# Bidirectional SSD and Fourier mixer block with modulated gated feed-forward

A Trainium2 kernel in Tile, and a series of changes to it. Each change is traced through the code, then its result is given.

The first phase normalises and modulates 2048 tokens and 256 context tokens, projects them on TensorE with weights split into high and low `F32R` parts, and writes convolved, gated and Fourier-transformed results to DRAM scratch. `ada_steps`, the forward state scan and `fourier_steps` are generators or callbacks interleaved with the projection blocks. The second phase walks 16 chunks of 128 tokens from last to first: `chunk_a` loads a chunk and updates the backward state, `chunk_b` builds masked decay weights in `ab` and `w` and accumulates into `yT`, and `chunk_c` applies the output projection, norm and residual. The third phase runs a gated feed-forward over four blocks of 512 tokens. Tiles come from tagged pools with a fixed number of slots, and Tile derives the semaphore waits from each tile's reads and writes.

## The inputs

The reference program's inputs, by name, type and shape:

~~~text
x: float32 [1, 2048, 1024]
c: float32 [1, 1024]
ctx: float32 [1, 256, 1024]
c_ctx: float32 [1024]
w_ada: float32 [1, 1024, 6144]
b_ada: float32 [1, 6144]
g_pre_mix: float32 [1, 1024]
g_post_mix: float32 [1, 1024]
g_pre_ffn: float32 [1, 1024]
g_post_ffn: float32 [1, 1024]
w_in: float32 [1, 1024, 2840]
conv_w: float32 [1, 1792, 7]
conv_b: float32 [1, 1792]
dt_bias: float32 [1, 2, 12]
a_log: float32 [1, 2, 12]
d_skip: float32 [1, 12]
g_ssd: float32 [1, 768]
w_out: float32 [1, 1024, 1024]
w_gate: float32 [1, 1024, 2816]
w_up: float32 [1, 1024, 2816]
w_down: float32 [1, 2816, 1024]
~~~

## The kernel

This version passes the check below.

~~~python
import math
from contextlib import ExitStack
import numpy as np
import concourse.bass as bass
import concourse.tile as tile
from concourse import mybir
from concourse._compat import with_exitstack
F32 = mybir.dt.float32
F32R = mybir.dt.float32r
BF16 = mybir.dt.bfloat16
I32 = mybir.dt.int32
AF = mybir.ActivationFunctionType
ALU = mybir.AluOpType
PSUM = bass.MemoryType.PSUM
DRAM = bass.MemoryType.DRAM
P = 128
D = 1024
KD = D // P
SEQ = 2048
CTX = 256
NCH = SEQ // P
HALF = 1024
ROW = 64
UF0, Z0, X0, B0, C0, DT0 = 0, 256, 1024, 1792, 2304, 2816
XB, BB, CB, ZB = 6, 4, 4, 6
NH = 12
HD = 64
NG = 4
HPG = 3
GW = HPG * HD
DFF = 2816
NF = DFF // P
EPS = 1e-6
BIG = 3.0e38
def shape_constants():
    i = np.arange(P)
    le = (i[:, None] <= i[None, :]).astype(np.float32)
    ge = np.ascontiguousarray(le.T)
    ident = np.eye(P, dtype=np.float32)
    mask = [np.where(m > 0, np.float32(BIG), np.float32(-BIG)).astype(np.float32) for m in (le, ge)]
    fold = np.zeros((P, 24), np.float32)
    fold[:24] = np.eye(24)
    fold[24:48] = np.eye(24)
    dft1 = np.zeros((2, HD, 2, 2, HD))
    f = np.arange(HD)
    ang = 2 * np.pi * ((f[:, None] * f[None, :]) % HD) / HD
    s = 1.0 / math.sqrt(SEQ * HD)
    for g in range(2):
        dft1[g, :, 0, g, :] = np.cos(ang) * s
        dft1[g, :, 1, g, :] = -np.sin(ang) * s
    dft1 = dft1.reshape(P, 4 * HD).astype(np.float32)
    k_c = np.concatenate([ident, le, ge, mask[0], mask[1], fold, dft1], axis=1)
    n1 = np.arange(P)[:, None, None, None]
    p = np.arange(4)[None, :, None, None]
    q = np.arange(4)[None, None, :, None]
    l1 = np.arange(P)[None, None, None, :]
    a2 = 2 * np.pi * ((n1 * (16 * l1 + p + 4 * q)) % SEQ) / SEQ
    k_f = np.stack([np.cos(a2), np.sin(a2)], axis=3).astype(np.float32)
    return {"k_c": np.ascontiguousarray(k_c), "k_f": np.ascontiguousarray(k_f)}
@with_exitstack
def fourier_ssd_block(ctx, tc, a, dbg=None):
    nc = tc.nc
    V, S, G, T = nc.vector, nc.scalar, nc.gpsimd, nc.tensor
    dma = nc.sync.dma_start
    stop_after = (dbg or {}).get("stop")
    x_d = a["x"].rearrange("b t d -> (b t) d")
    ctx_d = a["ctx"].rearrange("b t d -> (b t) d")
    w_in = a["w_in"].rearrange("l (k p) c -> p (l k) c", p=P)
    w_ada = a["w_ada"].rearrange("l d c -> (l d) c")
    w_out = a["w_out"].rearrange("l d c -> (l d) c")
    w_gate = a["w_gate"].rearrange("l (k p) c -> p (l k) c", p=P)
    w_up = a["w_up"].rearrange("l (k p) c -> p (l k) c", p=P)
    w_down = a["w_down"].rearrange("l d c -> (l d) c")
    out_d = a["out"].rearrange("b t d -> (b t) d")
    cp = ctx.enter_context(tc.tile_pool(name="cp", bufs=1))
    dp = ctx.enter_context(tc.tile_pool(name="dp", bufs=1, space=DRAM))
    pm = ctx.enter_context(tc.tile_pool(name="pm", bufs=2, space=PSUM))
    px = {}
    ap = ctx.enter_context(tc.tile_pool(name="ap", bufs=6))
    wp = ctx.enter_context(tc.tile_pool(name="wp", bufs=2))
    def mm(tag="tx"):
        return (pm if tag == "mm" else px["p"]).tile([P, 2, 512], F32, tag=tag, name=tag)
    def act(dt, w=512):
        return ap.tile([P, KD, w], dt, tag="act", name="act")
    def scratch(name, shape):
        return dp.tile(shape, F32, tag=name, name=name)
    def wsplit(src, shape):
        raw = wp.tile(shape, F32, tag="raw", name="raw", bufs=4)
        dma(raw, src)
        hi = wp.tile(shape, F32R, tag="hi", name="hi")
        S.copy(hi, raw)
        lo = wp.tile(shape, F32R, tag="lo", name="lo")
        V.tensor_tensor(lo, raw, hi.bitcast(F32), op=ALU.subtract)
        return hi, lo
    def rsqrt_cols(pool, ssq, n, scale):
        ms = pool.tile([P, n], F32, tag="rq_ms", name="rq_ms")
        V.tensor_scalar(ms, ssq, scale, EPS, ALU.mult, ALU.add)
        ih = pool.tile([P, n], I32, tag="rq_ih", name="rq_ih")
        V.tensor_scalar(ih, ms.bitcast(I32), 1, None, ALU.logical_shift_right)
        yi = pool.tile([P, n], I32, tag="rq_yi", name="rq_yi")
        V.tensor_scalar(yi, ih, -1, 0x5F3759DF, ALU.mult, ALU.add)
        V.tensor_scalar(ms, ms, -0.5, None, ALU.mult)
        y = yi.bitcast(F32)
        for it in range(3):
            t = pool.tile([P, n], F32, tag="rq_t", name="rq_t")
            V.tensor_tensor(t, y, y, op=ALU.mult)
            V.tensor_tensor(t, t, ms, op=ALU.mult)
            yn = pool.tile([P, n], F32, tag="rq_y", name="rq_y")
            V.scalar_tensor_tensor(yn, t, 1.5, y, ALU.add, ALU.mult)
            y = yn
        return y
    kc = cp.tile([P, 5 * P + 24 + 256], F32, name="kc")
    nc.scalar.dma_start(kc, a["k_c"])
    ident = kc[:, 0:P]
    tri = (kc[:, P : 2 * P], kc[:, 2 * P : 3 * P])
    mask = kc[:, 3 * P : 5 * P].rearrange("p (d q) -> p d q", d=2)
    fold = kc[0:48, 5 * P : 5 * P + 24]
    dft1 = kc[:, 5 * P + 24 :]
    ones = cp.tile([P, P], F32, name="ones")
    V.memset(ones, 1.0)
    p1s = ExitStack()
    p1 = p1s.enter_context(tc.tile_pool(name="p1", bufs=2))
    px["p"] = p1s.enter_context(tc.tile_pool(name="px1", bufs=2, space=PSUM))
    crow = p1.tile([16, P], F32, tag="v", name="crow")
    dma(crow[0:8, :], a["c"].rearrange("b (k p) -> (b k) p", p=P))
    dma(crow[8:16, :], a["c_ctx"].rearrange("(k p) -> k p", p=P))
    S.activation(crow, crow, AF.Silu)
    pt = mm()
    T.transpose(pt[:, 0, 0:16], crow, ident[0:16, 0:16])
    ccol = cp.tile([P, 16], F32, name="ccol")
    V.tensor_copy(ccol, pt[:, 0, 0:16])
    ccol2 = ccol.rearrange("p (j k) -> p k j", j=2)
    vrow = p1.tile([28, P], F32, tag="v", name="vrow")
    nc.scalar.dma_start(vrow[0:8, :], a["g_pre_mix"].rearrange("l (k p) -> (l k) p", p=P))
    nc.scalar.dma_start(vrow[8:14, :], a["g_ssd"].rearrange("l (k p) -> (l k) p", p=P))
    nc.scalar.dma_start(vrow[14:28, :], a["conv_b"].rearrange("l (k p) -> (l k) p", p=P))
    pt = mm()
    T.transpose(pt[:, 0, 0:28], vrow, ident[0:28, 0:28])
    vcol = cp.tile([P, 28], F32, name="vcol")
    V.tensor_copy(vcol, pt[:, 0, 0:28])
    gpre, gssd, convb = vcol[:, 0:8], vcol[:, 8:14], vcol[:, 14:28]
    convw = cp.tile([P, 14, 7], F32, name="convw")
    nc.scalar.dma_start(convw, a["conv_w"].rearrange("l (j p) k -> p (l j) k", p=P))
    dtb = cp.tile([P, 24], F32, name="dtb")
    nc.scalar.dma_start(dtb, a["dt_bias"].rearrange("l d h -> (l d h)").partition_broadcast(P))
    aneg = cp.tile([P, 24], F32, name="aneg")
    nc.scalar.dma_start(aneg, a["a_log"].rearrange("l d h -> (l d h)").partition_broadcast(P))
    S.activation(aneg, aneg, AF.Exp)
    V.tensor_scalar(aneg, aneg, -1.0, None, ALU.mult)
    dsk = cp.tile([P, NH], F32, name="dsk")
    nc.scalar.dma_start(dsk, a["d_skip"].rearrange("l h -> (l h)").partition_broadcast(P))
    bada = ap.tile([2, 2 * D], F32, name="bada", tag="act")
    nc.scalar.dma_start(bada, a["b_ada"].rearrange("l c -> (l c)")[0 : 2 * D].partition_broadcast(2))
    pa = [mm(), mm()]
    for kb in range(KD):
        wa = ap.tile([P, 2 * D], F32, tag="act", name="wa")
        dma(wa, w_ada[kb * P : (kb + 1) * P, 0 : 2 * D])
        for n in range(4):
            T.matmul(pa[n // 2][0:2, n % 2, :], ccol2[:, kb, :], wa[:, n * 512 : (n + 1) * 512],
                     start=kb == 0, stop=kb == KD - 1)
    mrow = ap.tile([2, 2 * D], F32, name="mrow", tag="act")
    for i in range(2):
        V.tensor_tensor(mrow[:, i * D : (i + 1) * D], pa[i][0:2].rearrange("p a b -> p (a b)"),
                        bada[:, i * D : (i + 1) * D], op=ALU.add)
    pt = mm()
    for j in range(16):
        T.transpose(pt[:, 0, 2 * j : 2 * j + 2], mrow[:, j * P : (j + 1) * P], ident[0:2, 0:2])
    shc = cp.tile([P, 2, 8], F32, name="shc")
    scc = cp.tile([P, 2, 8], F32, name="scc")
    ptv = pt[:, 0, 0:32].rearrange("p (m k s) -> p m s k", m=2, s=2)
    for s in range(2):
        V.tensor_copy(shc[:, s, :], ptv[:, 0, s, :])
        V.scalar_tensor_tensor(scc[:, s, :], ptv[:, 1, s, :], 1.0, gpre, ALU.add, ALU.mult)
    mods_d = [scratch(f"mod{i}", [1, D]) for i in range(4)]
    def ada_steps():
        for i in range(4):
            acc = p1.tile([P, D], F32, tag="adacc", name="adacc", bufs=1)
            for kb in range(KD):
                wa = wp.tile([P, D], F32, tag="raw", name="adaw", bufs=4)
                dma(wa, w_ada[kb * P : (kb + 1) * P, (2 + i) * D : (3 + i) * D])
                if kb == 0:
                    S.activation(acc, wa, AF.Copy, scale=ccol[:, kb : kb + 1])
                else:
                    S.activation(wa, wa, AF.Copy, scale=ccol[:, kb : kb + 1])
                    G.tensor_tensor(acc, acc, wa, op=ALU.add)
                yield
            ps = mm()
            for n in range(2):
                T.matmul(ps[0:1, n, :], ones[:, 0:1], acc[:, n * 512 : (n + 1) * 512], start=True, stop=True)
            br = wp.tile([1, D], F32, tag="raw", name="br", bufs=4)
            dma(br, a["b_ada"][:, (2 + i) * D : (3 + i) * D])
            V.tensor_tensor(br, br, ps[0:1].rearrange("p a b -> p (a b)"), op=ALU.add)
            if i != 1:
                gr = wp.tile([1, D], F32, tag="raw", name="gr", bufs=4)
                dma(gr, a[{0: "g_post_mix", 2: "g_pre_ffn", 3: "g_post_ffn"}[i]])
                if i == 2:
                    V.scalar_tensor_tensor(br, br, 1.0, gr, ALU.add, ALU.mult)
                else:
                    V.tensor_tensor(br, br, gr, op=ALU.mult)
            dma(mods_d[i], br)
            yield
    def prep(pool, src, hi, lo, scol, shcol, psum=mm):
        n = len(src)
        w = n * P
        xt = []
        ssq = pool.tile([P, 4], F32, tag="ssq", name="ssq")
        for t in range(n):
            xx = pool.tile([P, D], F32, tag="xt", name="xt", bufs=4)
            dma(xx, src[t])
            xt.append(xx)
            jk = pool.tile([P, D], BF16, tag="v", name="junk")
            S.activation(jk, xx, AF.Square, accum_out=ssq[:, t : t + 1])
        rstd = rsqrt_cols(pool, ssq[:, 0:n], n, 1.0 / D)
        for t in range(n):
            V.tensor_scalar(xt[t], xt[t], rstd[:, t : t + 1], None, ALU.mult)
        for kp in range(KD // 2):
            ps = psum()
            for kk in range(2):
                k = 2 * kp + kk
                for t in range(n):
                    T.transpose(ps[:, kk, t * P : (t + 1) * P], xt[t][:, k * P : (k + 1) * P], ident)
            for kk in range(2):
                k = 2 * kp + kk
                v = pool.tile([P, 512], F32, tag="v", name="v")
                S.activation(v[:, 0:w], ps[:, kk, 0:w], AF.Identity, bias=shcol[:, k : k + 1], scale=scol[:, k : k + 1])
                V.tensor_copy(hi[:, k, 0:w], v[:, 0:w])
                V.tensor_tensor(lo[:, k, 0:w], v[:, 0:w], hi[:, k, 0:w].bitcast(F32), op=ALU.subtract)
    lda = cp.tile([P, NCH, 24], F32, name="lda")
    eacs = cp.tile([P, NCH, 24], F32, name="eacs")
    scs = cp.tile([P, NCH + 2, 24], F32, name="scs")
    hdec = cp.tile([P, NCH + 2, 24], F32, name="hdec")
    acs_d = [scratch(f"acsd{h}", [8 * 24, P]) for h in range(2)]
    xtok_d = [scratch(f"xtok{h}", [8 if h < 2 else 2, P, XB * P]) for h in range(3)]
    btok_d = [scratch(f"btok{h}", [8 if h < 2 else 2, P, BB * P]) for h in range(3)]
    bT_d = [scratch(f"bT{h}", [BB, P, HALF]) for h in range(2)]
    cT_d = [scratch(f"cT{h}", [CB, P, HALF]) for h in range(2)]
    szT_d = [scratch(f"szT{h}", [ZB, P, HALF]) for h in range(2)]
    ufT_d = [[scratch(f"ufT{h}{j}", [P, HALF]) for j in range(2)] for h in range(2)]
    fT_d = [scratch(f"fT{j}", [P, SEQ]) for j in range(2)]
    hin_d = [scratch(f"hin{c}", [P, NH * HD]) for c in range(NCH)]
    def project(w, acts):
        hi, lo = w
        ps = mm("mm")
        for i, (xh, xl, n) in enumerate(acts):
            for k in range(KD):
                for j, (wt, xx) in enumerate(((hi, xh), (hi, xl), (lo, xh))):
                    T.matmul(ps[:, i, 0:n], wt[:, k, :], xx[:, k, 0:n],
                             start=k == 0 and j == 0, stop=k == KD - 1 and j == 2)
        return ps.rearrange("p a b -> p (a b)")
    def dt_section(acts, sec):
        nch = 8 if sec < 2 else 2
        c0 = 8 * sec
        n24 = nch * 24
        raw = p1.tile([P, KD, 24], F32, tag="v", name="dtraw")
        dma(raw, w_in[:, :, DT0 : DT0 + 24])
        w48 = p1.tile([P, KD, 48], F32R, tag="w48", name="w48", bufs=1)
        S.copy(w48[:, :, 0:24], raw)
        V.tensor_tensor(w48[:, :, 24:48], raw, w48[:, :, 0:24].bitcast(F32), op=ALU.subtract)
        ps = mm()
        for i, (xh, xl, n) in enumerate(acts):
            for k in range(KD):
                full = (w48[:, k, :], xh[:, k, 0:n], 48)
                part = (w48[:, k, 0:24], xl[:, k, 0:n], 24)
                for j, (wt, xx, m) in enumerate((full, part) if k == 0 else (part, full)):
                    T.matmul(ps[0:m, i, 0:n], wt, xx, start=k == 0 and j == 0, stop=k == KD - 1 and j == 1)
        sb = p1.tile([48, HALF], F32, tag="tok", name="dt_sb")
        S.copy(sb[:, 0 : nch * P], ps[0:48].rearrange("p a b -> p (a b)")[:, 0 : nch * P])
        pt = mm()
        for t in range(nch):
            T.matmul(pt[:, 0, t * 24 : (t + 1) * 24], sb[:, t * P : (t + 1) * P], fold, start=True, stop=True)
        def tl(nm):
            return p1.tile([P, 192], F32, tag="dt_" + nm, name="dt_" + nm, bufs=1)[:, 0:n24]
        def b24(t):
            return t.unsqueeze(1).to_broadcast([P, nch, 24])
        def v3(t):
            return t.rearrange("p (c h) -> p c h", h=24)
        v, u, z, q = tl("v"), tl("u"), tl("z"), tl("q")
        V.tensor_tensor(v3(v), v3(pt[:, 0, 0:n24]), b24(dtb), op=ALU.add)
        V.scalar_tensor_tensor(u, v, -1.0, v, ALU.mult, ALU.max)
        S.activation(u, u, AF.Sigmoid, scale=-1.0)
        V.tensor_scalar(z, u, -1.0, 2.0, ALU.mult, ALU.add)
        V.reciprocal(z, z)
        V.tensor_tensor(z, u, z, op=ALU.mult)
        V.tensor_tensor(u, z, z, op=ALU.mult)
        V.tensor_scalar(q, u, 1.0 / 17, None, ALU.mult)
        for m in (15, 13, 11, 9, 7, 5, 3):
            V.scalar_tensor_tensor(q, q, 1.0 / m, u, ALU.add, ALU.mult)
        V.scalar_tensor_tensor(q, q, 1.0, z, ALU.add, ALU.mult)
        V.tensor_scalar(v, v, 0.0, None, ALU.max)
        dt = tl("z2")
        V.scalar_tensor_tensor(dt, q, 2.0, v, ALU.mult, ALU.add)
        da = tl("da")
        V.tensor_tensor(v3(da), v3(dt), b24(aneg), op=ALU.mult)
        ps = mm()
        for d in range(2):
            T.matmul(v3(ps[:, 0, 0:n24])[:, :, d * NH : (d + 1) * NH], tri[d], v3(da)[:, :, d * NH : (d + 1) * NH],
                     start=True, stop=True)
        T.matmul(ps[:, 1, 0:n24], ones, da, start=True, stop=True)
        ac = tl("q")
        V.tensor_copy(ac, ps[:, 0, 0:n24])
        V.tensor_tensor(z, ps[:, 1, 0:n24], ac, op=ALU.subtract)
        S.activation(z, z, AF.Exp)
        V.tensor_tensor(scs[:, c0 : c0 + nch, :].rearrange("p c h -> p (c h)"), z, dt, op=ALU.mult)
        S.activation(hdec[:, c0 : c0 + nch, :].rearrange("p c h -> p (c h)"), ps[:, 1, 0:n24], AF.Exp)
        if sec < 2:
            S.activation(eacs[:, c0 : c0 + nch, :].rearrange("p c h -> p (c h)"), ac, AF.Exp)
            V.tensor_scalar(u, dt, 1.2e-38, None, ALU.max)
            S.activation(u, u, AF.Ln)
            V.tensor_tensor(lda[:, c0 : c0 + nch, :].rearrange("p c h -> p (c h)"), u, ac, op=ALU.subtract)
            pt = mm()
            at = p1.tile([96, 2, P], F32, tag="v", name="dt_at")
            for i in range(2):
                T.transpose(pt[0:96, i, 0:P], ac[:, i * 96 : (i + 1) * 96], ident)
            V.tensor_copy(at, pt[0:96, :, 0:P])
            dma(acs_d[sec].rearrange("(i r) q -> r i q", i=2), at)
    def conv(ps, n, row, j):
        u = p1.tile([P, HALF], F32, tag="u", name="u")[:, 0:n]
        S.copy(u, ps[:, 0:n])
        acc = p1.tile([P, HALF], F32, tag="acc", name="acc")[:, 0:n]
        V.tensor_scalar(acc, u, convw[:, j, 3:4], convb[:, j : j + 1], ALU.mult, ALU.add)
        ur = u.rearrange("p (r c) -> p r c", c=row)
        ar = acc.rearrange("p (r c) -> p r c", c=row)
        for k in (2, 4, 1, 5, 0, 6):
            off = k - 3
            w = row - abs(off)
            o, i = max(0, -off), max(0, off)
            V.scalar_tensor_tensor(ar[:, :, o : o + w], ur[:, :, i : i + w], convw[:, j, k : k + 1],
                                   ar[:, :, o : o + w], ALU.mult, ALU.add)
        S.activation(acc, acc, AF.Silu)
        return acc
    def to_tokens(acc, n, dst, j):
        nt = n // P
        pt = mm()
        ptf = pt.rearrange("p a b -> p (a b)")
        for t in range(nt):
            T.transpose(ptf[:, t * P : (t + 1) * P], acc[:, t * P : (t + 1) * P], ident)
        st = p1.tile([P, HALF], F32, tag="tok", name="tok")[:, 0:n]
        S.copy(st, ptf[:, 0:n])
        dma(dst.rearrange("t p c -> p t c")[:, :, j * P : (j + 1) * P], st.rearrange("p (t c) -> p t c", c=P))
    def column_block(kind, j, sec, ps):
        n = CTX if sec == 2 else HALF
        row = CTX if sec == 2 else ROW
        if kind == "x":
            to_tokens(conv(ps, n, row, j), n, xtok_d[sec], j)
        elif kind == "B":
            acc = conv(ps, n, row, XB + j)
            to_tokens(acc, n, btok_d[sec], j)
            if sec < 2:
                dma(bT_d[sec][j], acc)
        elif kind == "C":
            dma(cT_d[sec][j], conv(ps, n, row, XB + BB + j))
        elif kind == "z":
            sz = p1.tile([P, HALF], F32, tag="tok", name="sz")
            S.activation(sz, ps, AF.Silu)
            dma(szT_d[sec][j], sz)
        elif kind == "u":
            uf = p1.tile([P, HALF], F32, tag="tok", name="uf")
            S.copy(uf, ps)
            dma(ufT_d[sec][j], uf)
    off = {"u": UF0, "z": Z0, "x": X0, "B": B0, "C": C0}
    def wide(ps):
        return ps[:, :, 0 : 2 * GW]
    def wide_sb(t):
        return t.rearrange("p (a b) -> p a b", a=2)
    def hb(t, n=HD):
        return t.unsqueeze(2).to_broadcast([P, t.shape[1], n])
    def heads(t):
        return t.rearrange("p (h e) -> p h e", e=HD)
    def chunk_state(pool, ci, d, xt, bt, h_prev, tag, nb=2, inplace=False):
        xd = pool.tile([P, NH * HD], F32, tag="xd", name="xd")
        V.tensor_tensor(heads(xd), heads(xt), hb(scs[:, ci, d * NH : (d + 1) * NH]), op=ALU.mult)
        ps = mm()
        for g in range(NG):
            T.matmul(ps[:, g // 2, (g % 2) * GW : (g % 2 + 1) * GW], bt[:, g * P : (g + 1) * P],
                     xd[:, g * GW : (g + 1) * GW], start=True, stop=True)
        h = h_prev if inplace else pool.tile([P, NH * HD], F32, tag=tag, name=tag, bufs=nb)
        if h_prev is None:
            V.tensor_copy(wide_sb(h), wide(ps))
        else:
            V.tensor_tensor(heads(h), heads(h_prev), hb(hdec[:, ci, d * NH : (d + 1) * NH]), op=ALU.mult)
            V.tensor_tensor(wide_sb(h), wide(ps), wide_sb(h), op=ALU.add)
        return h
    hstate = {"f": None, "b": None}
    hbfin_d = scratch("hbfin", [P, NH * HD])
    def load_tok(pool, c):
        sec, i = (2, c - NCH) if c >= NCH else divmod(c, 8)
        xt = pool.tile([P, NH * HD], F32, tag="l_x", name="l_x")
        dma(xt, xtok_d[sec][i])
        bt = pool.tile([P, BB * P], F32, tag="l_b", name="l_b")
        dma(bt, btok_d[sec][i])
        return xt, bt
    def scan_context():
        t16 = load_tok(p1, NCH)
        t17 = load_tok(p1, NCH + 1)
        hf = chunk_state(p1, NCH, 0, *t16, None, "h")
        hstate["f"] = chunk_state(p1, NCH + 1, 0, *t17, hf, "h")
        h = chunk_state(p1, NCH + 1, 1, *t17, None, "hc", 1)
        h = chunk_state(p1, NCH, 1, *t16, h, "hc", 1, True)
        dma(hbfin_d, h)
    def scan_forward(c):
        dma(hin_d[c], hstate["f"])
        if c < NCH - 1:
            hstate["f"] = chunk_state(p1, c, 0, *load_tok(p1, c), hstate["f"], "h")
    def butterfly(dst, src, pool):
        s = pool[:, 0:2, :]
        d = pool[:, 2:4, :]
        V.tensor_tensor(s, src[:, 0:2, :], src[:, 2:4, :], op=ALU.add)
        V.tensor_tensor(d, src[:, 0:2, :], src[:, 2:4, :], op=ALU.subtract)
        V.tensor_tensor(dst(0), s[:, 0, :], s[:, 1, :], op=ALU.add)
        V.tensor_tensor(dst(2), s[:, 0, :], s[:, 1, :], op=ALU.subtract)
        re, im = slice(0, P), slice(P, 2 * P)
        V.tensor_tensor(dst(1)[:, re], d[:, 0, re], d[:, 1, im], op=ALU.add)
        V.tensor_tensor(dst(1)[:, im], d[:, 0, im], d[:, 1, re], op=ALU.subtract)
        V.tensor_tensor(dst(3)[:, re], d[:, 0, re], d[:, 1, im], op=ALU.subtract)
        V.tensor_tensor(dst(3)[:, im], d[:, 0, im], d[:, 1, re], op=ALU.add)
    def fourier_steps():
        tt = ap.tile([P, 4, 4, 256], F32, tag="act", name="f_t")
        wk = ap.tile([P, 4, 4, 256], F32, tag="act", name="f_w")
        for fb in range(2):
            uf = wk[:, 0:2].rearrange("p a b c -> p (a b c)")
            for h in range(2):
                dma(uf[:, h * HALF : (h + 1) * HALF], ufT_d[h][fb])
            for j in range(4):
                ps = mm()
                for m in range(4):
                    n2 = 4 * m + j
                    T.matmul(ps[:, m // 2, (m % 2) * 256 : (m % 2 + 1) * 256], uf[:, n2 * P : (n2 + 1) * P], dft1,
                             start=True, stop=True)
                va = wk[:, 2]
                S.copy(va.rearrange("p (a b) c -> p a (b c)", a=2), ps)
                butterfly(lambda p: tt[:, p, j, :], va, wk[:, 3])
                for p in range(1, 4):
                    if j == 0:
                        continue
                    th = -2 * math.pi * j * p / 16
                    cr, ci = math.cos(th), math.sin(th)
                    if j * p == 4:
                        cr = 0.0
                    xx = tt[:, p, j, :]
                    tm = wk[:, 3, 0, :]
                    V.tensor_scalar(tm, xx, cr, None, ALU.mult)
                    tn = wk[:, 3, 1, :]
                    V.tensor_copy(tn, xx)
                    V.scalar_tensor_tensor(xx[:, 0:P], tn[:, P : 2 * P], -ci, tm[:, 0:P], ALU.mult, ALU.add)
                    V.scalar_tensor_tensor(xx[:, P : 2 * P], tn[:, 0:P], ci, tm[:, P : 2 * P], ALU.mult, ALU.add)
                yield
            fo = wk[:, 0:2].rearrange("p a b c -> p (a b c)")
            fov = fo.rearrange("p (l q r) -> p r q l", q=4, r=4)
            for p in range(4):
                kf = p1.tile([P, 4, 2, P], F32, tag="u", name="kf")
                dma(kf, a["k_f"][:, p])
                gg = p1.tile([P, 4, 256], F32, tag="acc", name="gg")
                butterfly(lambda q: gg[:, q, :], tt[:, p], wk[:, 3])
                ps = mm()
                for q in range(4):
                    for i in range(2):
                        T.matmul(ps[:, 0, q * P : (q + 1) * P], gg[:, q, i * P : (i + 1) * P], kf[:, q, i, :],
                                 start=i == 0, stop=i == 1)
                S.copy(fov[:, p], ps[:, 0, :].rearrange("p (q l) -> p q l", q=4))
                yield
            dma(fT_d[fb], fo)
    blocks = []
    for sec in (2, 0, 1):
        blocks.append(("dt", 0, sec))
        blocks += [("B", j, sec) for j in range(BB)] + [("x", j, sec) for j in range(XB)]
        if sec == 0:
            blocks += [("C", j, sec) for j in range(CB)] + [("u", j, sec) for j in range(2)]
            blocks += [("z", j, sec) for j in range(ZB)]
        elif sec == 1:
            blocks += [("u", j, sec) for j in range(2)] + [("C", j, sec) for j in range(CB)]
            blocks += [("z", j, sec) for j in range(ZB)]
    def prep_section(sec, i):
        n = 2 if sec == 2 else 4
        base = 0 if sec == 2 else sec * HALF + i * 512
        src = [(ctx_d if sec == 2 else x_d)[base + t * P : base + (t + 1) * P, :] for t in range(n)]
        s = 1 if sec == 2 else 0
        hi, lo = act(F32R), act(F32R)
        prep(p1, src, hi, lo, scc[:, s, :], shc[:, s, :])
        return hi, lo, n * P
    ada = ada_steps()
    fnet = None
    acts = {2: [prep_section(2, 0)]}
    acts[0] = [prep_section(0, 0)]
    wq = {}
    def want(bi):
        if bi < len(blocks) and bi not in wq and blocks[bi][0] != "dt":
            kind, j, sec = blocks[bi]
            c0 = off[kind] + j * P
            wq[bi] = wsplit(w_in[:, :, c0 : c0 + P], [P, KD, P])
    scan_todo = []
    for bi, (kind, j, sec) in enumerate(blocks):
        for l in range(3):
            want(bi + l)
        if kind == "dt":
            if sec == 0:
                acts[0].append(prep_section(0, 1))
                scan_todo.append(scan_context)
            if sec == 1:
                acts[1].append(prep_section(1, 1))
                scan_todo += [lambda c=c: scan_forward(c) for c in range(8)]
            dt_section(acts[sec], sec)
            continue
        if sec == 0 and kind == "z" and j == 3:
            acts[1] = [prep_section(1, 0)]
        ps = project(wq.pop(bi), acts[sec])
        column_block(kind, j, sec, ps)
        next(ada, None)
        if sec == 1 and kind == "u" and j == 1:
            fnet = fourier_steps()
        if fnet is not None:
            next(fnet, None)
            next(fnet, None)
        if sec == 1 and kind == "x" and j == XB - 1:
            scan_todo += [lambda c=c: scan_forward(c) for c in range(8, NCH)]
        for _ in range(2):
            if scan_todo:
                scan_todo.pop(0)()
    for _ in ada:
        pass
    for _ in fnet:
        pass
    for f in scan_todo:
        f()
    p1s.close()
    if stop_after == 1:
        for nm, t in (("xtok0", xtok_d[0]), ("btok1", btok_d[1]), ("bT1", bT_d[1]), ("cT0", cT_d[0]), ("szT1", szT_d[1]),
                      ("fT0", fT_d[0]), ("fT1", fT_d[1]), ("hin0", hin_d[0]), ("hin15", hin_d[15]), ("hbfin", hbfin_d),
                      ("mod0", mods_d[0]), ("mod2", mods_d[2]), ("acsd1", acs_d[1])):
            if nm in a:
                dma(a[nm], t)
        for nm, t in (("scs", scs), ("eacs", eacs), ("hdec", hdec)):
            dma(a[nm], t)
        return
    x2_d = [scratch(f"x2{c}", [P, D]) for c in range(NCH)]
    p2s = ExitStack()
    p2 = p2s.enter_context(tc.tile_pool(name="p2", bufs=2, reuse_waits="tile"))
    py = p2s.enter_context(tc.tile_pool(name="py", bufs=1, space=PSUM, reuse_waits="tile"))
    pa_ = p2s.enter_context(tc.tile_pool(name="pa", bufs=2, space=PSUM, reuse_waits="tile"))
    def bank():
        return pa_.tile([P, 512], F32, tag="a", name="a")
    wo_hi, wo_lo = [act(F32R) for _ in range(2)], [act(F32R) for _ in range(2)]
    for k in range(KD):
        raw = wp.tile([P, D], F32, tag="raw", name="wo", bufs=4)
        dma(raw, w_out[k * P : (k + 1) * P, :])
        if k >= 2:
            S.activation(raw, raw, AF.Copy, scale=gssd[:, k - 2 : k - 1])
        for n in range(2):
            rn = raw[:, n * 512 : (n + 1) * 512]
            S.copy(wo_hi[n][:, k, :], rn)
            V.tensor_tensor(wo_lo[n][:, k, :], rn, wo_hi[n][:, k, :].bitcast(F32), op=ALU.subtract)
    gmix = p2.tile([P, D], F32, name="gmix", bufs=1)
    dma(gmix, mods_d[0].rearrange("a d -> (a d)").partition_broadcast(P))
    h_b = p2.tile([P, NH * HD], F32, tag="h_b", name="h_b")
    dma(h_b, hbfin_d)
    hs = {"b": h_b}
    def chunk_a(c):
        s, i = divmod(c, 8)
        cs = slice(i * P, (i + 1) * P)
        xt, bt = load_tok(p2, c)
        hf = p2.tile([P, NH * HD], F32, tag="l_h", name="l_h", bufs=1)
        dma(hf, hin_d[c])
        bT = p2.tile([P, BB, P], F32, tag="l_bT", name="l_bT")
        dma(bT, bT_d[s].rearrange("g n q -> n g q")[:, :, cs])
        cT = p2.tile([P, CB, P], F32, tag="l_cT", name="l_cT")
        dma(cT, cT_d[s].rearrange("g n q -> n g q")[:, :, cs])
        sz = p2.tile([P, ZB, P], F32, tag="l_sz", name="l_sz")
        dma(sz, szT_d[s].rearrange("j f q -> f j q")[:, :, cs])
        fch = p2.tile([P, 2, P], F32, tag="l_f", name="l_f")
        for j in range(2):
            dma(fch[:, j, :], fT_d[j][:, c * P : (c + 1) * P])
        xr = wp.tile([P, D], F32, tag="raw", name="xr", bufs=4)
        dma(xr, x_d[c * P : (c + 1) * P, :])
        ps = bank()
        for g in range(NG):
            T.matmul(ps[:, g * P : (g + 1) * P], bT[:, g, :], cT[:, g, :], start=True, stop=True)
        sc = p2.tile([P, NG, P], F32, tag="sc", name="sc")
        S.copy(sc.rearrange("p g q -> p (g q)"), ps)
        offs = []
        for d, h in ((0, hf), (1, hs["b"])):
            t = p2.tile([P, NH * HD], F32, tag=f"off{d}", name=f"off{d}", bufs=2 - d)
            for hh in range(2):
                ps = bank()
                for gg in range(2):
                    g = 2 * hh + gg
                    T.matmul(ps[:, gg * GW : (gg + 1) * GW], cT[:, g, :], h[:, g * GW : (g + 1) * GW],
                             start=True, stop=True)
                e0 = d * NH + hh * 6
                V.tensor_tensor(heads(t[:, hh * 2 * GW : (hh + 1) * 2 * GW]), heads(ps[:, 0 : 2 * GW]),
                                hb(eacs[:, c, e0 : e0 + 6]), op=ALU.mult)
            offs.append(t)
        xs = p2.tile([P, NH * HD], F32, tag="xs", name="xs")
        G.tensor_tensor(heads(xs), heads(xt), hb(dsk), op=ALU.mult)
        G.tensor_tensor(offs[0], offs[0], offs[1], op=ALU.add)
        G.tensor_tensor(offs[0], offs[0], xs, op=ALU.add)
        if c > 0:
            xd = p2.tile([P, NH * HD], F32, tag="xs", name="xd")
            G.tensor_tensor(heads(xd), heads(xt), hb(scs[:, c, NH:]), op=ALU.mult)
            h = p2.tile([P, NH * HD], F32, tag="h_b", name="h_b")
            G.tensor_tensor(heads(h), heads(hs["b"]), hb(hdec[:, c, NH:]), op=ALU.mult)
            for hh in range(2):
                ps = bank()
                for gg in range(2):
                    g = 2 * hh + gg
                    T.matmul(ps[:, gg * GW : (gg + 1) * GW], bt[:, g * P : (g + 1) * P], xd[:, g * GW : (g + 1) * GW],
                             start=True, stop=True)
                hv = h[:, hh * 2 * GW : (hh + 1) * 2 * GW]
                V.tensor_tensor(hv, hv, ps[:, 0 : 2 * GW], op=ALU.add)
            hs["b"] = h
        return xt, sc, offs[0], sz, fch, xr
    def chunk_b(c, xt, sc, off, sz, fch, xr):
        s, i = divmod(c, 8)
        yT = py.tile([P, 2, 512], F32, tag="y", name="y").rearrange("p a b -> p (a b)")
        for j in range(XB):
            T.matmul(yT[:, j * P : (j + 1) * P], off[:, j * P : (j + 1) * P], ident, start=j % 4 == 0, stop=False)
        av = acs_d[s][i * 24 : (i + 1) * 24].rearrange("(d h) q -> d h q", d=2)
        for g in range(NG):
            ab = p2.tile([P, 2, HPG, P], F32, tag="ab", name="ab", bufs=3)
            for d in range(2):
                dma(ab[:, d], av[d, g * HPG : (g + 1) * HPG].partition_broadcast(P))
            V.tensor_tensor(ab, ab, mask.unsqueeze(2).to_broadcast([P, 2, HPG, P]), op=ALU.min)
            for d in range(2):
                for r in range(HPG):
                    e = d * NH + g * HPG + r
                    S.activation(ab[:, d, r, :], ab[:, d, r, :], AF.Exp, bias=lda[:, c, e : e + 1])
            w = p2.tile([P, HPG, P], F32, tag="w", name="w")
            V.tensor_tensor(w, ab[:, 0], ab[:, 1], op=ALU.add)
            V.tensor_tensor(w, w, sc[:, g, :].unsqueeze(1).to_broadcast([P, HPG, P]), op=ALU.mult)
            for r in range(HPG):
                h = g * HPG + r
                T.matmul(yT[(h % 2) * HD : (h % 2 + 1) * HD, (h // 2) * P : (h // 2 + 1) * P],
                         xt[:, h * HD : (h + 1) * HD], w[:, r, :], start=False, stop=h in (6, 7, NH - 2, NH - 1))
        yg = p2.tile([P, ZB, P], F32, tag="yg", name="yg")
        V.tensor_tensor(yg.rearrange("p j q -> p (j q)"), yT[:, 0 : ZB * P], sz.rearrange("p j q -> p (j q)"), op=ALU.mult)
        yh = wp.tile([P, KD, P], F32R, tag="hi", name="yh")
        yl = wp.tile([P, KD, P], F32R, tag="lo", name="yl")
        S.copy(yh[:, 2:, :], yg)
        V.tensor_tensor(yl[:, 2:, :], yg, yh[:, 2:, :].bitcast(F32), op=ALU.subtract)
        S.copy(yh[:, 0:2, :], fch)
        V.tensor_tensor(yl[:, 0:2, :], fch, yh[:, 0:2, :].bitcast(F32), op=ALU.subtract)
        sq = p2.tile([P, ZB, P], F32, tag="sq", name="sq", bufs=1)
        S.activation(sq, yg, AF.Square)
        V.tensor_tensor(sq[:, 0:3], sq[:, 0:3], sq[:, 3:6], op=ALU.add)
        V.tensor_tensor(sq[:, 0], sq[:, 0], sq[:, 1], op=ALU.add)
        sm = p2.tile([P, P], F32, tag="sm", name="sm")
        V.tensor_tensor(sm, sq[:, 0], sq[:, 2], op=ALU.add)
        return yh, yl, sm, xr
    def out_mm(ps, yh, yl, ks):
        for n in range(2):
            for k in ks:
                for j, (a_, w_) in enumerate(((yh, wo_hi[n]), (yl, wo_hi[n]), (yh, wo_lo[n]))):
                    T.matmul(ps[:, n, :], a_[:, k, :], w_[:, k, :], start=k == ks[0] and j == 0,
                             stop=k == ks[-1] and j == 2)
        return ps.rearrange("p a b -> p (a b)")
    def chunk_c(c, yh, yl, sm, xr):
        pf = out_mm(mm("mm"), yh, yl, (0, 1))
        o = wp.tile([P, D], F32, tag="raw", name="o", bufs=4)
        S.copy(o, pf)
        ps = bank()
        T.matmul(ps[:, 0:1], sm, ones[:, 0:1], start=True, stop=True)
        rs = rsqrt_cols(p2, ps[:, 0:1], 1, 1.0 / (NH * HD))
        pyo = out_mm(mm("mm"), yh, yl, range(2, KD))
        V.scalar_tensor_tensor(o, pyo, rs, o, ALU.mult, ALU.add)
        jk = p2.tile([P, D], BF16, tag="jk", name="jk", bufs=1)
        sq = p2.tile([P, 1], F32, tag="sq1", name="sq1")
        S.activation(jk, o, AF.Square, accum_out=sq)
        rs = rsqrt_cols(p2, sq, 1, 1.0 / D)
        V.scalar_tensor_tensor(o, o, rs, gmix, ALU.mult, ALU.mult)
        V.tensor_tensor(xr, xr, o, op=ALU.add)
        dma(x2_d[c], xr)
    pend = chunk_a(NCH - 1)
    for c in range(NCH - 1, -1, -1):
        cur = pend
        if c > 0:
            pend = chunk_a(c - 1)
        chunk_c(c, *chunk_b(c, *cur))
    p2s.close()
    if stop_after == 2:
        for c in range(NCH):
            dma(a["x2"][c], x2_d[c])
        return
    p3s = ExitStack()
    p3 = p3s.enter_context(tc.tile_pool(name="p3", bufs=2, reuse_waits="tile"))
    pac = p3s.enter_context(tc.tile_pool(name="pac", bufs=2, space=PSUM, reuse_waits="tile"))
    def fmm(which):
        return (pm if which == 0 else pac).tile([P, 2, 512], F32, tag="mm", name="fmm")
    gffn = p3.tile([P, D], F32, name="gffn", bufs=1)
    dma(gffn, mods_d[3].rearrange("a d -> (a d)").partition_broadcast(P))
    mcol = p3.tile([P, 16], F32, name="mcol", bufs=1)
    mr = p3.tile([16, P], F32, name="mr", bufs=1)
    dma(mr[0:8, :], mods_d[1].rearrange("a (k p) -> (a k) p", p=P))
    dma(mr[8:16, :], mods_d[2].rearrange("a (k p) -> (a k) p", p=P))
    pt = fmm(1)
    T.transpose(pt[:, 0, 0:16], mr, ident[0:16, 0:16])
    V.tensor_copy(mcol, pt[:, 0, 0:16])
    def ffn_prep(b, which):
        hi, lo = act(F32R), act(F32R)
        prep(p3, [x2_d[4 * b + t] for t in range(4)], hi, lo, mcol[:, 8:16], mcol[:, 0:8], lambda: fmm(which))
        return hi, lo
    def ffn(b, xh, xl, gu, nxt):
        hh = [act(F32R) for _ in range(3)]
        hl = [act(F32R)] + [p3.tile([P, KD, 512], F32R, tag="actx", name="actx") for _ in range(2)]
        for f in range(NF):
            ps = fmm(gu)
            for i, wsrc in enumerate((w_gate, w_up)):
                whi, wlo = wsplit(wsrc[:, :, f * P : (f + 1) * P], [P, KD, P])
                for k in range(KD):
                    for j, (wt, xx) in enumerate(((whi, xh), (whi, xl), (wlo, xh))):
                        T.matmul(ps[:, i, :], wt[:, k, :], xx[:, k, :], start=k == 0 and j == 0, stop=k == KD - 1 and j == 2)
            sg = p3.tile([P, 512], F32, tag="sg", name="sg")
            S.activation(sg, ps[:, 0, :], AF.Silu)
            V.tensor_tensor(sg, ps[:, 1, :], sg, op=ALU.mult)
            th, tl_ = hh[f // 8][:, f % 8, :], hl[f // 8][:, f % 8, :]
            S.copy(th, sg)
            V.tensor_tensor(tl_, sg, th.bitcast(F32), op=ALU.subtract)
        os_ = [p3.tile([P, D], F32, tag="fo", name="fo", bufs=4) for _ in range(4)]
        sq = p3.tile([P, 4, 2], F32, tag="fsq", name="fsq")
        res = None
        for n in range(2):
            which = gu if n else 1 - gu
            acc = [fmm(which) for _ in range(2)]
            for fp in range(NF // 2):
                src = w_down[2 * fp * P : 2 * (fp + 1) * P, n * 512 : (n + 1) * 512]
                whi, wlo = wsplit(src.rearrange("(f p) c -> p f c", p=P), [P, 2, 512])
                for ff in range(2):
                    f = 2 * fp + ff
                    for t in range(4):
                        for j, (hx, wt) in enumerate(((hh, whi), (hl, whi), (hh, wlo))):
                            T.matmul(acc[t // 2][:, t % 2, :], hx[f // 8][:, f % 8, t * P : (t + 1) * P], wt[:, ff, :],
                                     start=f == 0 and j == 0, stop=f == NF - 1 and j == 2)
            for t in range(4):
                ot = os_[t][:, n * 512 : (n + 1) * 512]
                V.tensor_copy(ot, acc[t // 2][:, t % 2, :])
                jk = p3.tile([P, 512], BF16, tag="fjk", name="fjk")
                S.activation(jk, ot, AF.Square, accum_out=sq[:, t, n : n + 1])
            if n == 0:
                res = nxt()
        ss = p3.tile([P, 4], F32, tag="fss", name="fss")
        V.tensor_tensor(ss, sq[:, :, 0], sq[:, :, 1], op=ALU.add)
        rs = rsqrt_cols(p3, ss, 4, 1.0 / D)
        for t in range(4):
            x2 = p3.tile([P, D], F32, tag="xt", name="fx", bufs=4)
            dma(x2, x2_d[4 * b + t])
            V.scalar_tensor_tensor(os_[t], os_[t], rs[:, t : t + 1], gffn, ALU.mult, ALU.mult)
            V.tensor_tensor(os_[t], os_[t], x2, op=ALU.add)
            dma(out_d[(4 * b + t) * P : (4 * b + t + 1) * P, :], os_[t])
        return res
    order = [3, 2, 1, 0]
    gu = 0
    cur = ffn_prep(order[0], 1)
    for n, b in enumerate(order):
        nxt = (lambda: ffn_prep(order[n + 1], 1 - gu)) if n < 3 else (lambda: None)
        cur = ffn(b, *cur, gu, nxt)
        gu = 1 - gu
    p3s.close()
_INS = ["x", "c", "ctx", "c_ctx", "w_ada", "b_ada", "g_pre_mix", "g_post_mix", "g_pre_ffn", "g_post_ffn", "w_in",
        "conv_w", "conv_b", "dt_bias", "a_log", "d_skip", "g_ssd", "w_out", "w_gate", "w_up", "w_down"]
def kernel(**inputs):
    import concourse.bacc as _bacc
    from concourse.bass_utils import run_bass_kernel_spmd as _run
    nc = _bacc.Bacc("TRN2", target_bir_lowering=False, num_devices=1, dynamic_dma_scratch_size=1024)
    arrays, args = {}, {}
    consts = shape_constants()
    for name in _INS + list(consts):
        arr = np.ascontiguousarray(consts[name] if name in consts else inputs[name])
        arrays[f"in_{name}_dram"] = arr
        args[name] = nc.dram_tensor(f"in_{name}_dram", arr.shape, mybir.dt.from_np(arr.dtype), kind="ExternalInput").ap()
    args["out"] = nc.dram_tensor("out_0_dram", (1, SEQ, D), F32, kind="ExternalOutput").ap()
    with tile.TileContext(nc) as tc:
        fourier_ssd_block(tc, args)
    r = _run(nc, [arrays], core_ids=[0])
    return r.results[0]["out_0_dram"]
~~~

## The check

Each version is built for the chip and then run in the instruction-level simulator with its race detector on. The run must end, and the outputs must be finite and agree with the reference within bounds. A version can fail by a data race (a PSUM bank conflict among them), a semaphore race, a deadlock, NaN or inf, wrong values, a read of memory that it has not written, or a refusal by the build. The simulator fills memory that was never written with NaN and refuses most reads of bytes that still belong to an earlier tile. Tile gives a tile its slot at its first write; tiles of one tag take their slots in the order in which the code first writes them, while other ready work may be reordered; a deadlock over slots is found when the kernel is built.

## Change 1, to the kernel above

~~~diff
--- before.py
+++ after.py
@@ -179,9 +179,9 @@
                 wa = wp.tile([P, D], F32, tag="raw", name="adaw", bufs=4)
                 dma(wa, w_ada[kb * P : (kb + 1) * P, (2 + i) * D : (3 + i) * D])
                 if kb == 0:
-                    S.activation(acc, wa, AF.Copy, scale=ccol[:, kb : kb + 1])
+                    G.tensor_scalar(acc, wa, ccol[:, kb : kb + 1], None, ALU.mult)
                 else:
-                    S.activation(wa, wa, AF.Copy, scale=ccol[:, kb : kb + 1])
+                    G.tensor_scalar(wa, wa, ccol[:, kb : kb + 1], None, ALU.mult)
                     G.tensor_tensor(acc, acc, wa, op=ALU.add)
                 yield
             ps = mm()
@@ -199,18 +199,20 @@
                     V.tensor_tensor(br, br, gr, op=ALU.mult)
             dma(mods_d[i], br)
             yield
-    def prep(pool, src, hi, lo, scol, shcol, psum=mm):
-        n = len(src)
+    def prep(pool, src, n, hi, lo, scol, shcol, rstd=None, psum=mm):
         w = n * P
         xt = []
-        ssq = pool.tile([P, 4], F32, tag="ssq", name="ssq")
+        if rstd is None:
+            ssq = pool.tile([P, 4], F32, tag="ssq", name="ssq")
         for t in range(n):
             xx = pool.tile([P, D], F32, tag="xt", name="xt", bufs=4)
-            dma(xx, src[t])
+            dma(xx, src[t] if isinstance(src, list) else src[t * P : (t + 1) * P, :])
             xt.append(xx)
-            jk = pool.tile([P, D], BF16, tag="v", name="junk")
-            S.activation(jk, xx, AF.Square, accum_out=ssq[:, t : t + 1])
-        rstd = rsqrt_cols(pool, ssq[:, 0:n], n, 1.0 / D)
+            if rstd is None:
+                jk = pool.tile([P, D], BF16, tag="v", name="junk")
+                S.activation(jk, xx, AF.Square, accum_out=ssq[:, t : t + 1])
+        if rstd is None:
+            rstd = rsqrt_cols(pool, ssq[:, 0:n], n, 1.0 / D)
         for t in range(n):
             V.tensor_scalar(xt[t], xt[t], rstd[:, t : t + 1], None, ALU.mult)
         for kp in range(KD // 2):
@@ -471,11 +473,10 @@
             blocks += [("z", j, sec) for j in range(ZB)]
     def prep_section(sec, i):
         n = 2 if sec == 2 else 4
-        base = 0 if sec == 2 else sec * HALF + i * 512
-        src = [(ctx_d if sec == 2 else x_d)[base + t * P : base + (t + 1) * P, :] for t in range(n)]
+        src = ctx_d if sec == 2 else x_d[sec * HALF + i * 512 : sec * HALF + (i + 1) * 512]
         s = 1 if sec == 2 else 0
         hi, lo = act(F32R), act(F32R)
-        prep(p1, src, hi, lo, scc[:, s, :], shc[:, s, :])
+        prep(p1, src, n, hi, lo, scc[:, s, :], shc[:, s, :])
         return hi, lo, n * P
     ada = ada_steps()
     fnet = None
@@ -532,6 +533,7 @@
             dma(a[nm], t)
         return
     x2_d = [scratch(f"x2{c}", [P, D]) for c in range(NCH)]
+    ssq3 = cp.tile([P, NCH], F32, name="ssq3")
     p2s = ExitStack()
     p2 = p2s.enter_context(tc.tile_pool(name="p2", bufs=2, reuse_waits="tile"))
     py = p2s.enter_context(tc.tile_pool(name="py", bufs=1, space=PSUM, reuse_waits="tile"))
@@ -665,7 +667,8 @@
         S.activation(jk, o, AF.Square, accum_out=sq)
         rs = rsqrt_cols(p2, sq, 1, 1.0 / D)
         V.scalar_tensor_tensor(o, o, rs, gmix, ALU.mult, ALU.mult)
-        V.tensor_tensor(xr, xr, o, op=ALU.add)
+        G.tensor_tensor(xr, xr, o, op=ALU.add)
+        S.activation(jk, xr, AF.Square, accum_out=ssq3[:, c : c + 1])
         dma(x2_d[c], xr)
     pend = chunk_a(NCH - 1)
     for c in range(NCH - 1, -1, -1):
@@ -693,8 +696,10 @@
     T.transpose(pt[:, 0, 0:16], mr, ident[0:16, 0:16])
     V.tensor_copy(mcol, pt[:, 0, 0:16])
     def ffn_prep(b, which):
+        px["p"] = None
         hi, lo = act(F32R), act(F32R)
-        prep(p3, [x2_d[4 * b + t] for t in range(4)], hi, lo, mcol[:, 8:16], mcol[:, 0:8], lambda: fmm(which))
+        rstd = rsqrt_cols(p3, ssq3[:, 4 * b : 4 * b + 4], 4, 1.0 / D)
+        prep(p3, [x2_d[4 * b + t] for t in range(4)], 4, hi, lo, mcol[:, 8:16], mcol[:, 0:8], rstd, lambda: fmm(which))
         return hi, lo
     def ffn(b, xh, xl, gu, nxt):
         hh = [act(F32R) for _ in range(3)]
~~~

The change moves the `adaw` scaling and the `xr` residual add to GpSimd, gives `prep` a count `n` of 128-row blocks and an optional `rstd`, and has `chunk_c` store sums of squares in `ssq3` for `ffn_prep`. Two things are to be checked: whether each `ssq3` column holds its chunk's finished sum when `rsqrt_cols` reads it, and whether the slices `prep` takes of `src` name the same rows as before.

`ssq3` is one `[P, NCH]` tile of `cp`, a pool that stays open through all three phases. In `chunk_c`, `G.tensor_tensor(xr, xr, o, op=ALU.add)` finishes the row, and `S.activation(jk, xr, AF.Square, accum_out=ssq3[:, c : c + 1])` sums the 1024 squares of the same `xr` that `dma(x2_d[c], xr)` stores. The loop takes c from 15 to 0, so each of the 16 columns has one writer. `ffn_prep` reads columns 4b to 4b+3 on VectorE, a tracked read after the ScalarE writes, so a semaphore wait separates them. `rstd` column t comes from column 4b+t and scales `x2_d[4 * b + t]`, so sum and row agree.

For the context, `src` is `ctx_d` and n is 2, so `src[t * P : (t + 1) * P, :]` names rows 0–127 and 128–255. For x, `src` begins at sec·1024 + i·512 and holds 512 rows, and t from 0 to 3 names the four blocks that `base + t * P` named. `ffn_prep` passes a list and takes `src[t]`. Every load names the intended 128 rows.

Verdict: it passes the check.

Result: the version passed the check.

## Change 2, on top of change 1

This one passes the check and is taken as given; some later changes start from it.

~~~diff
--- before.py
+++ after.py
@@ -113,7 +113,7 @@
     nc.scalar.dma_start(kc, a["k_c"])
     ident = kc[:, 0:P]
     tri = (kc[:, P : 2 * P], kc[:, 2 * P : 3 * P])
-    mask = kc[:, 3 * P : 5 * P].rearrange("p (d q) -> p d q", d=2)
+    mask = (kc[:, 3 * P : 4 * P], kc[:, 4 * P : 5 * P])
     fold = kc[0:48, 5 * P : 5 * P + 24]
     dft1 = kc[:, 5 * P + 24 :]
     ones = cp.tile([P, P], F32, name="ones")
@@ -227,8 +227,9 @@
                 S.activation(v[:, 0:w], ps[:, kk, 0:w], AF.Identity, bias=shcol[:, k : k + 1], scale=scol[:, k : k + 1])
                 V.tensor_copy(hi[:, k, 0:w], v[:, 0:w])
                 V.tensor_tensor(lo[:, k, 0:w], v[:, 0:w], hi[:, k, 0:w].bitcast(F32), op=ALU.subtract)
-    lda = cp.tile([P, NCH, 24], F32, name="lda")
+    acs = cp.tile([P, NCH, 24], F32, name="acs")
     eacs = cp.tile([P, NCH, 24], F32, name="eacs")
+    dts = cp.tile([P, NCH, 24], F32, name="dts")
     scs = cp.tile([P, NCH + 2, 24], F32, name="scs")
     hdec = cp.tile([P, NCH + 2, 24], F32, name="hdec")
     acs_d = [scratch(f"acsd{h}", [8 * 24, P]) for h in range(2)]
@@ -289,7 +290,10 @@
             V.scalar_tensor_tensor(q, q, 1.0 / m, u, ALU.add, ALU.mult)
         V.scalar_tensor_tensor(q, q, 1.0, z, ALU.add, ALU.mult)
         V.tensor_scalar(v, v, 0.0, None, ALU.max)
-        dt = tl("z2")
+        if sec < 2:
+            dt = dts[:, c0 : c0 + nch, :].rearrange("p c h -> p (c h)")
+        else:
+            dt = tl("z2")
         V.scalar_tensor_tensor(dt, q, 2.0, v, ALU.mult, ALU.add)
         da = tl("da")
         V.tensor_tensor(v3(da), v3(dt), b24(aneg), op=ALU.mult)
@@ -298,7 +302,7 @@
             T.matmul(v3(ps[:, 0, 0:n24])[:, :, d * NH : (d + 1) * NH], tri[d], v3(da)[:, :, d * NH : (d + 1) * NH],
                      start=True, stop=True)
         T.matmul(ps[:, 1, 0:n24], ones, da, start=True, stop=True)
-        ac = tl("q")
+        ac = acs[:, c0 : c0 + nch, :].rearrange("p c h -> p (c h)") if sec < 2 else tl("q")
         V.tensor_copy(ac, ps[:, 0, 0:n24])
         V.tensor_tensor(z, ps[:, 1, 0:n24], ac, op=ALU.subtract)
         S.activation(z, z, AF.Exp)
@@ -306,9 +310,6 @@
         S.activation(hdec[:, c0 : c0 + nch, :].rearrange("p c h -> p (c h)"), ps[:, 1, 0:n24], AF.Exp)
         if sec < 2:
             S.activation(eacs[:, c0 : c0 + nch, :].rearrange("p c h -> p (c h)"), ac, AF.Exp)
-            V.tensor_scalar(u, dt, 1.2e-38, None, ALU.max)
-            S.activation(u, u, AF.Ln)
-            V.tensor_tensor(lda[:, c0 : c0 + nch, :].rearrange("p c h -> p (c h)"), u, ac, op=ALU.subtract)
             pt = mm()
             at = p1.tile([96, 2, P], F32, tag="v", name="dt_at")
             for i in range(2):
@@ -529,15 +530,15 @@
                       ("mod0", mods_d[0]), ("mod2", mods_d[2]), ("acsd1", acs_d[1])):
             if nm in a:
                 dma(a[nm], t)
-        for nm, t in (("scs", scs), ("eacs", eacs), ("hdec", hdec)):
+        for nm, t in (("dts", dts), ("scs", scs), ("eacs", eacs), ("hdec", hdec)):
             dma(a[nm], t)
         return
     x2_d = [scratch(f"x2{c}", [P, D]) for c in range(NCH)]
     ssq3 = cp.tile([P, NCH], F32, name="ssq3")
     p2s = ExitStack()
-    p2 = p2s.enter_context(tc.tile_pool(name="p2", bufs=2, reuse_waits="tile"))
-    py = p2s.enter_context(tc.tile_pool(name="py", bufs=1, space=PSUM, reuse_waits="tile"))
-    pa_ = p2s.enter_context(tc.tile_pool(name="pa", bufs=2, space=PSUM, reuse_waits="tile"))
+    p2 = p2s.enter_context(tc.tile_pool(name="p2", bufs=2))
+    py = p2s.enter_context(tc.tile_pool(name="py", bufs=1, space=PSUM))
+    pa_ = p2s.enter_context(tc.tile_pool(name="pa", bufs=2, space=PSUM))
     def bank():
         return pa_.tile([P, 512], F32, tag="a", name="a")
     wo_hi, wo_lo = [act(F32R) for _ in range(2)], [act(F32R) for _ in range(2)]
@@ -619,13 +620,18 @@
             ab = p2.tile([P, 2, HPG, P], F32, tag="ab", name="ab", bufs=3)
             for d in range(2):
                 dma(ab[:, d], av[d, g * HPG : (g + 1) * HPG].partition_broadcast(P))
-            V.tensor_tensor(ab, ab, mask.unsqueeze(2).to_broadcast([P, 2, HPG, P]), op=ALU.min)
             for d in range(2):
                 for r in range(HPG):
                     e = d * NH + g * HPG + r
-                    S.activation(ab[:, d, r, :], ab[:, d, r, :], AF.Exp, bias=lda[:, c, e : e + 1])
+                    V.scalar_tensor_tensor(ab[:, d, r, :], ab[:, d, r, :], acs[:, c, e : e + 1], mask[d],
+                                           ALU.subtract, ALU.min)
+            S.activation(ab, ab, AF.Exp)
             w = p2.tile([P, HPG, P], F32, tag="w", name="w")
-            V.tensor_tensor(w, ab[:, 0], ab[:, 1], op=ALU.add)
+            for r in range(HPG):
+                e = g * HPG + r
+                S.activation(ab[:, 1, r, :], ab[:, 1, r, :], AF.Copy, scale=dts[:, c, NH + e : NH + e + 1])
+                V.scalar_tensor_tensor(w[:, r, :], ab[:, 0, r, :], dts[:, c, e : e + 1], ab[:, 1, r, :],
+                                       ALU.mult, ALU.add)
             V.tensor_tensor(w, w, sc[:, g, :].unsqueeze(1).to_broadcast([P, HPG, P]), op=ALU.mult)
             for r in range(HPG):
                 h = g * HPG + r
@@ -662,7 +668,7 @@
         rs = rsqrt_cols(p2, ps[:, 0:1], 1, 1.0 / (NH * HD))
         pyo = out_mm(mm("mm"), yh, yl, range(2, KD))
         V.scalar_tensor_tensor(o, pyo, rs, o, ALU.mult, ALU.add)
-        jk = p2.tile([P, D], BF16, tag="jk", name="jk", bufs=1)
+        jk = p2.tile([P, D], BF16, tag="w", name="jk")
         sq = p2.tile([P, 1], F32, tag="sq1", name="sq1")
         S.activation(jk, o, AF.Square, accum_out=sq)
         rs = rsqrt_cols(p2, sq, 1, 1.0 / D)
@@ -682,8 +688,8 @@
             dma(a["x2"][c], x2_d[c])
         return
     p3s = ExitStack()
-    p3 = p3s.enter_context(tc.tile_pool(name="p3", bufs=2, reuse_waits="tile"))
-    pac = p3s.enter_context(tc.tile_pool(name="pac", bufs=2, space=PSUM, reuse_waits="tile"))
+    p3 = p3s.enter_context(tc.tile_pool(name="p3", bufs=2))
+    pac = p3s.enter_context(tc.tile_pool(name="pac", bufs=2, space=PSUM))
     def fmm(which):
         return (pm if which == 0 else pac).tile([P, 2, 512], F32, tag="mm", name="fmm")
     gffn = p3.tile([P, D], F32, name="gffn", bufs=1)
~~~

## Change 3, on top of change 1

~~~diff
--- before.py
+++ after.py
@@ -179,9 +179,9 @@
                 wa = wp.tile([P, D], F32, tag="raw", name="adaw", bufs=4)
                 dma(wa, w_ada[kb * P : (kb + 1) * P, (2 + i) * D : (3 + i) * D])
                 if kb == 0:
-                    G.tensor_scalar(acc, wa, ccol[:, kb : kb + 1], None, ALU.mult)
+                    S.activation(acc, wa, AF.Copy, scale=ccol[:, kb : kb + 1])
                 else:
-                    G.tensor_scalar(wa, wa, ccol[:, kb : kb + 1], None, ALU.mult)
+                    S.activation(wa, wa, AF.Copy, scale=ccol[:, kb : kb + 1])
                     G.tensor_tensor(acc, acc, wa, op=ALU.add)
                 yield
             ps = mm()
~~~

The change returns the scaling of `wa` by `ccol` in `ada_steps` from GpSimd to `S.activation` with `AF.Copy`, leaving the accumulation on GpSimd. Two things are to be checked: whether `AF.Copy` with a per-partition `scale` gives the same product as the `tensor_scalar`, and whether each GpSimd add into `acc` is ordered after the ScalarE writes of `acc` and `wa`.

`scale=ccol[:, kb : kb + 1]` is a [128, 1] operand, one factor per partition. The Trainium skill's page "ScalarE: Activation LUTs" states that an ACTIVATE computes func(scale * in + bias), with the affine as one fused multiply-add of a single rounding, and that copy sits in every table set. With `AF.Copy` and no bias passed, the result is `wa` times `ccol` in fp32, the product that `ALU.mult` forms.

In each pass ScalarE writes `acc` at kb 0. For kb 1 to 7 it scales `wa` in place, and `G.tensor_tensor(acc, acc, wa, op=ALU.add)` reads both tiles. These are read-after-write pairs on tracked tiles, so a semaphore wait stands before the add for its `wa`, and before the first add for `acc`. Later adds read the previous add's `acc`, tracked in the same way. Tag `adacc` has one slot, so the next pass's ScalarE write waits until both `ones` matmuls have released the old `acc`. For kb 1 to 7 the `raw` slot of `wa` is released after its add, and at kb 0 after the write of `acc`. All eight products enter `acc` complete.

Verdict: it passes the check.

Result: the version passed the check.

## Change 4, on top of change 1

~~~diff
--- before.py
+++ after.py
@@ -624,6 +624,7 @@
                 for r in range(HPG):
                     e = d * NH + g * HPG + r
                     S.activation(ab[:, d, r, :], ab[:, d, r, :], AF.Exp, bias=lda[:, c, e : e + 1])
+            V.tensor_tensor(ab, ab, mask.unsqueeze(2).to_broadcast([P, 2, HPG, P]), op=ALU.min)
             w = p2.tile([P, HPG, P], F32, tag="w", name="w")
             V.tensor_tensor(w, ab[:, 0], ab[:, 1], op=ALU.add)
             V.tensor_tensor(w, w, sc[:, g, :].unsqueeze(1).to_broadcast([P, HPG, P]), op=ALU.mult)
~~~

The change adds a second `min` of `ab` against `mask`, placed after the `Exp` activations and before the two directions are summed into `w`. Two things are to be checked: whether every `ab` entry, on both sides of each mask, keeps its intended weight through the added `min`, and whether that in-place write is ordered after all six `Exp` writes and before the read for `w`.

`mask` holds `BIG`, 3.0e38, where a direction keeps a pair and -3.0e38 where it excludes one. The first `min` leaves -3e38 in excluded entries, and `Exp` turns those into 0. The added `V.tensor_tensor(ab, ab, mask.unsqueeze(2)` then takes min(0, -3e38), which is -3e38, while a kept entry e gives min(e, 3e38) = e. The two masks come from `le` and `ge`, which overlap only on the diagonal. In each 128 by 128 plane, 16256 of 16384 entries are therefore excluded by exactly one direction and now weigh -3e38 in that direction instead of 0.

The in-place write reads all of `ab` after the six ScalarE `Exp` writes, and the sum reads it next; both are tracked dependencies, so the order holds.

`V.tensor_tensor(w, ab[:, 0], ab[:, 1], op=ALU.add)` makes each such entry about -3e38, still finite. The next line multiplies it by `sc`, a sum of 128 products of `bT` and `cT`. Any magnitude of `sc` above 1.135 carries the product past 3.4028e38 to infinity. `T.matmul` then receives a non-finite `w[:, r, :]`.

Verdict: it produces NaN or inf.

Result: the version produced NaN or inf.

~~~text
NonfiniteError: w_5550 has 15903 nonfinite elements, 97.064208984375%
~~~

## Change 5, on top of change 1

~~~diff
--- before.py
+++ after.py
@@ -619,7 +619,6 @@
             ab = p2.tile([P, 2, HPG, P], F32, tag="ab", name="ab", bufs=3)
             for d in range(2):
                 dma(ab[:, d], av[d, g * HPG : (g + 1) * HPG].partition_broadcast(P))
-            V.tensor_tensor(ab, ab, mask.unsqueeze(2).to_broadcast([P, 2, HPG, P]), op=ALU.min)
             for d in range(2):
                 for r in range(HPG):
                     e = d * NH + g * HPG + r
~~~

The change removes the `min` of `ab` against `mask` that preceded the `Exp` activations in `chunk_b`. Two things are to be checked: whether the pairs each direction must exclude still contribute zero to `w`, and whether the argument `ab` plus `lda` stays within the range where `Exp` is finite for every pair.

`ab` arrives by DMA as cumulative sums of `da` at column q, and `lda` holds ln(dt) minus the cumulative sum at partition k. The exponent is therefore ac[q] - ac[k] + ln(dt). In direction 0, `tri[0]` makes ac a running sum from the chunk's start, and the plane built from `le` excluded k > q. With the `min` gone, nothing sends those exponents to -3e38, so excluded pairs get positive weights in `w` instead of 0. Direction 1 mirrors this for k < q.

`da` is `dt` times `aneg`, and `aneg` is -exp(a_log), so no term is positive. On the kept side the difference is at or below 0. On the excluded side it is the sum of |da| over the positions between q and k, up to 127 terms, and grows with distance. Float32 `Exp` overflows above 88.72, which an average of 0.70 per step reaches over 127 steps. A head whose |da| averages well above that passes the limit, ln(dt) included, in the far corner of its plane.

The infinity is written by `S.activation(ab[:, d, r, :], ab[:, d, r, :], AF.Exp`, before any line forms `w`, so it is met ahead of the wrong finite weights.

Verdict: it produces NaN or inf.

Result: the version produced NaN or inf.

~~~text
NonfiniteError: dt.float32@ab_5539_set+256:[[768, 128], [1, 128]]_acted has 2862 nonfinite elements, 17.46826171875%
~~~

## Change 6, on top of change 2

~~~diff
--- before.py
+++ after.py
@@ -113,7 +113,7 @@
     nc.scalar.dma_start(kc, a["k_c"])
     ident = kc[:, 0:P]
     tri = (kc[:, P : 2 * P], kc[:, 2 * P : 3 * P])
-    mask = (kc[:, 3 * P : 4 * P], kc[:, 4 * P : 5 * P])
+    mask = kc[:, 3 * P : 5 * P].rearrange("p (d q) -> p d q", d=2)
     fold = kc[0:48, 5 * P : 5 * P + 24]
     dft1 = kc[:, 5 * P + 24 :]
     ones = cp.tile([P, P], F32, name="ones")
~~~

The change turns `mask` from a tuple of two column slices of `kc` into one rearranged three-dimensional view, while `chunk_b` still indexes it as `mask[d]`. Two things are to be checked: whether `mask[d]` names the full 128-partition plane for direction `d` that `scalar_tensor_tensor` needs, and whether the rearranged view covers the same columns of `kc` in the same order.

`kc` is a tile of 128 partitions, and `kc[:, 3 * P : 5 * P].rearrange("p (d q) -> p d q", d=2)` has axes p, d, q of sizes 128, 2, 128. In `chunk_b` the operand is written `mask[d]`, one index on the first axis. On the earlier tuple that index picked a plane. On the view it picks partition d and leaves the axes d and q, a [2, 128] operand. The Trainium skill's page "SBUF — State Buffer" states that a compute engine takes an operand's partitions from dim 0 of its access pattern, so this operand claims 2 partitions.

The columns are right: d = 0 covers 384 to 511 and d = 1 covers 512 to 639 of `kc`, the same ranges in the same order as the two slices. Only the axis that the index lands on is wrong.

The first use comes while the kernel is traced, in `chunk_b(15)` at g = 0, d = 0, r = 0. `V.scalar_tensor_tensor` gets `ab[:, d, r, :]` with 128 partitions and `mask[d]` with 2. The operands cannot be paired, and the build stops there.

Verdict: the build refuses it.

Result: the version was refused by the build.

~~~text
AssertionError: scalar_tensor_tensor partition size mismatch: AP[0] has 128 partitions, AP[2] has 2 partitions
  line 780, in kernel: fourier_ssd_block(tc, args)
  line 684, in fourier_ssd_block: chunk_c(c, *chunk_b(c, *cur))
  line 626, in chunk_b: V.scalar_tensor_tensor(ab[:, d, r, :], ab[:, d, r, :], acs[:, c, e : e + 1], mask[d],
~~~

## Change 7, on top of change 2

~~~diff
--- before.py
+++ after.py
@@ -183,7 +183,8 @@
                 else:
                     G.tensor_scalar(wa, wa, ccol[:, kb : kb + 1], None, ALU.mult)
                     G.tensor_tensor(acc, acc, wa, op=ALU.add)
-                yield
+                if kb % 2:
+                    yield
             ps = mm()
             for n in range(2):
                 T.matmul(ps[0:1, n, :], ones[:, 0:1], acc[:, n * 512 : (n + 1) * 512], start=True, stop=True)
~~~

The change makes `ada_steps` yield after every second `kb`, so a `next(ada, None)` that loads weights issues two blocks instead of one. Two things are to be checked: whether the four slots of tag `raw` can still be freed in first-write order among `adaw`, `br`, `gr` and the `wsplit` tiles, and whether all eight products reach `acc` before its `ones` matmul in each pass.

Tag `raw` has 4 slots. An `adaw` tile is written, scaled and added into `acc` within its own kb, so its last access precedes the next `adaw`'s first write even with two per `next(ada, None)`. `br` and `gr` end inside one step too. A `wsplit` tile can be held longer: `want(bi + 2)` runs before `project(bi)`, and tag `hi` has 2 slots, so its `S.copy(hi, raw)` waits for the matmuls of block bi. Those read `hi` and `lo` tiles whose `raw` tiles came earlier, and no later `raw` tile. Every wait for a slot therefore points at work ahead of it in `raw` order, and no circle closes.

`if kb % 2:` yields after kb 1, 3, 5 and 7. A resumed generator continues at its next kb, so kb 0 writes `acc` and kb 1 to 7 add to it, all ahead of `ps = mm()`. The two `ones` matmuls read `acc` after the seventh add, a tracked dependency. A pass takes 5 steps, four passes take 20, and the 54 projection blocks call `next(ada, None)` 54 times, so every `mods_d` row is written.

Verdict: it passes the check.

Result: the version passed the check.
